# A change to a kernel

A Trainium2 kernel in raw Bass. Each change is traced through the code before it is run; then its result is given, and at the end why.

## The inputs

From the reference program:

~~~python
D_MODEL = 1024
BATCH = 1
SEQ = 512
DEPTH = 1
HEAD_DIM = 64
D_MIX = D_MODEL
A_HEADS = D_MIX // 2 // HEAD_DIM
A_KV = A_HEADS // 4
B_HEADS = D_MIX // 2 // HEAD_DIM
B_KV = B_HEADS // 4
D_A = A_HEADS * HEAD_DIM
D_B = B_HEADS * HEAD_DIM
KV_A = A_KV * HEAD_DIM
KV_B = B_KV * HEAD_DIM
N_HEADS_TOTAL = A_HEADS + B_HEADS
SWA_WINDOW = 128
ATTN_BLOCK = 128
CMP_LEN = 32
CMP_STRIDE = 16
CMP_HIDDEN = 256
SEL_LEN = 64
SEL_TOPK = 16
NSA_WINDOW = 512
NSA_Q_CHUNK = 32
N_NSA_BRANCHES = 3
N_BUCKETS = 32
MAX_DISTANCE = 128
FORCE_BONUS = 1e4
EPS = 1e-6
PROJ_SIZES = (D_A, KV_A, KV_A, D_A,
              D_B, KV_B, KV_B, KV_B, KV_B, KV_B, KV_B, D_B, B_HEADS * N_NSA_BRANCHES)
D_PROJ = sum(PROJ_SIZES)
CONV_WIDTH = D_MODEL
CONV_K = 3
RET_HEADS = 4
RET_QK_DIM = D_MODEL // RET_HEADS
RET_V_DIM = 2 * RET_QK_DIM
RET_QK = RET_HEADS * RET_QK_DIM
RET_V = RET_HEADS * RET_V_DIM
CHUNK = 128
ROPE_BASE = 10000.0
D_FF = -(-8 * D_MODEL // (3 * 256)) * 256
def setup_inputs(seed=0):
    out = dict(first_inputs(seed))
    for name, value in second_inputs(seed + 1).items():
        if name != "x":
            out[name + "_2"] = value
    return out
def setup_inputs(seed=0):
    import zlib
    import numpy as np
    out = dict(_drawn_inputs(seed))
    spreads = {}
    factors = {'b_ada': 8.0,
     'norm_gain': 3.95,
     'b_nsa_gate': 8.0,
     'q_gain_a': 8.0,
     'k_gain_a': 8.0,
     'sinks': 32.564,
     'q_gain_b': 8.0,
     'k_gain_cmp': 8.0,
     'k_gain_sel': 8.0,
     'k_gain_win': 8.0,
     'cmp_pos_k': 8.0,
     'w_cmp_k1': 3.727,
     'w_cmp_k2': 3.877,
     'rel_bias': 2.795,
     'g_ret_2': 14.527,
     'g_ffn_2': 5.334}
    for name, (base, spread) in spreads.items():
        noise = np.random.default_rng([zlib.crc32(name.encode()), seed]).standard_normal(out[name].shape)
        drawn = base * np.exp(spread * noise) if base else spread * noise
        out[name] = __import__('jax').numpy.asarray(drawn.astype(out[name].dtype))
    for name, factor in factors.items():
        out[name] = (out[name] * factor).astype(out[name].dtype)
    return out
~~~

## The kernel

This version passes the check below. Parts that the changes do not touch are left out, as marked.

~~~python
from contextlib import ExitStack
import numpy as np
import concourse.bass as bass
from concourse import mybir
F32 = mybir.dt.float32
F32R = mybir.dt.float32r
ACT = mybir.ActivationFunctionType
ALU = mybir.AluOpType
AX = mybir.AxisListType.X
P = 128
S = 512
NI = S // P
D = 1024
KT = D // P
SLOTS = 4
AHEAD = 2
HD = 64
EPS = 1e-6
BIG = 1e30
LINE = 384
NC_PAD = 32
CMP_T = 16
RET_HEADS = 4
STRIP = S + (NI - 1) * P
D_FF = 2816
FT = D_FF // P
KC, VC, KS, VS, KW, VW, KA, VA, QA, QB, ZA, ZB = 0, 1, 2, 3, 4, 5, 6, 7, 8, 12, 16, 20
ROW_OUTS = 6
ROW_COL = 1792
IN_COLS = [512, 640]
Q_COLS = [0, 1280]
Z_COLS = [768, 2560]
GB_COL = 3072
GA_COL, GR_COL = 9216, 10240
V_C, V_ADA, V_NORM, V_CONV, V_RET, V_MIX, V_FFN, V_FIN, V_GAIN = 0, 8, 32, 40, 64, 80, 88, 96, 104
N_VEC = 110
VEC_DMAS, SMALL_DMAS = 3, 26
X_ORDER = (6, 7, 0, 1, 2, 3, 4, 5)
X_ACT = 6
PHASE_OUTS = (16, 9, KT, 3 * KT, 2 * KT, 4 * RET_HEADS, 16 + KT, KT, KT, 2 * FT, KT)
PHASE_UNITS = (KT + 10, 9, KT, 3 * KT, 2 * KT, 8 * RET_HEADS, 16 + KT, 2 * KT, KT, 2 * FT, 3 * KT)
_, U_Z, U_WO, U_CONV, U_YA, U_QKV, U_GATE, U_YR, U_O, U_FF, U_DOWN = (
    sum(PHASE_UNITS[:n]) for n in range(len(PHASE_UNITS)))
_, O_Z, O_WO, O_CONV, O_YA, O_QKV, O_GATE, O_YR, O_O, O_FF, O_DOWN = (
    sum(PHASE_OUTS[:n]) for n in range(len(PHASE_OUTS)))
N_OUTS = sum(PHASE_OUTS)
U_KA, U_Q = KT, KT + 2
U_OF = U_Z - ZA
NORM_TILES = [QA, QA + 1, QA + 2, QA + 3, QB, QB + 1, QB + 2, QB + 3, KA, KS, KW]
NORM_GAINS = [0, 0, 0, 0, 1, 1, 1, 1, 2, 4, 5]
NORM_GROUPS = [(0, 4), (4, 8), (8, 11)]
STATS_IN = {(16, 1): (0, 1), (17, 0): (2,), (17, 1): (3,), (17, 2): (4, 5), (18, 0): (6,), (18, 1): (7,), (18, 2): (8,),
            (19, 0): (9,), (19, 1): (10,)}
HMS_AT = {17: 0, 18: 1, 19: 2}
CS_BANK = (4, 1)
CONVERT_AT = 61
GB_AT = 7
VAL_AT = 4
U_LAST = U_Z + 8
BCAST_AT = {18: (0, 1), 19: (2, 3), 20: (4, 5), 21: (6, 7), 22: (8,), 23: (9, 10)}
NORM_O = [O_WO, O_O, O_DOWN]
FIN_ORDER = (1, 2, 3, 0)
MIX_TILES = ((0,), (1, 2), (3, 4), (5,), (6,), (7,), (), ())
FFN_TILES = ((0, 1), (2, 3, 4), (5, 6, 7), ())
RS_BANK = [(O_QKV + j) % 4 for j in range(4)]
N_GROUPS = 3 * NI
N_ATT = 8 * N_GROUPS
STEPS = N_ATT + 9
TAIL_LAST = N_ATT + 5
class Step:
    def __init__(self, s):
        self.group, n = divmod(s, 8)
        self.i, self.branch = divmod(self.group, 3)
        self.j, self.g = divmod(n, 2)
        self.head = 4 * self.g + self.j
        blocks = self.i + 1 if self.branch else min(2, self.i + 1)
        self.width = P * blocks
        self.first_block = self.i + 1 - blocks
def norm_group(t):
    return [a <= t < b for a, b in NORM_GROUPS].index(True)
def att(s):
    return Step(s)
def tails_at(s):
    return [(i, half) for i in range(NI) for half in range(2)
            if s == (24 * i + 29 + half if i < NI - 1 else 24 * i + 13 + 16 * half)]
class Own:
    def __init__(self, eng, sem):
        self.eng, self.sem, self.base, self.n, self.it, self.per = eng, sem, 0, 0, None, 0
    def __call__(self, ins):
        ins.then_inc(self.sem, 1)
        self.n += 1
        return ins
    def wait(self):
        v = self.base + self.n
        self.eng.wait_ge(self.sem, v if self.it is None else self.it * self.per + v)
    def begin(self, it, per, first=0):
        self.base += self.n
        self.n, self.it, self.per = 0, it, per
        self.base -= first * per
        self.first = first
    def end(self, count):
        assert self.n == self.per, (self.n, self.per)
        self.base += self.first * self.per + count * self.per
        self.n, self.it = 0, None
def at(it, per, base):
    return base if it is None else it * per + base
def hybrid_block(nc, x, c, w_ada, b_ada, norm_gain, w_in, b_nsa_gate, q_gain_a, k_gain_a, sinks,
# ... lines 108 to 111 left out
    line_dram = nc.dram_tensor("bias_line", [16, 16, LINE], F32).ap()
    x1_dram = nc.dram_tensor("x1_spill", [P, KT, S], F32).ap()
    with ExitStack() as stack:
        KB = 1024
        BASE = 16512
        def sb(name, shape, kb, dt=F32):
            return nc.alloc_sbuf_tensor_at(name, shape, dt, offset=BASE + int(kb * KB))
        def sem(name):
            return stack.enter_context(nc.semaphore(name))
# ... lines 121 to 124 left out
        def const(name, shape, dt=F32):
            t = sb(name, shape, c_at[0] / KB, dt)
            c_at[0] += (int(np.prod(shape[1:])) * 4 + 31) // 32 * 32
            return t
# ... lines 129 to 132 left out
        ones1 = const("ones1", [P, 1])
        half_sel = const("half_select", [P, 2])
        minus_half = const("minus_half", [P, 1])
        csilu = const("csilu", [P, 8])
# ... lines 137 to 166 left out
        coef = const("coefficient", [P, 2, 8])
        assert c_at[0] <= 56 * KB, c_at
        cos_t = sb("cos", [P, S], 56)
        sin_t = sb("sin", [P, S], 58)
        R = 60
        x_t = sb("x_t", [P, KT, S], R + 131)
        x_tok = sb("x_tok", [P, NI, D], R)
        x_r = sb("x_rstd", [P, KT, S], R)
        t_h = sb("t_h", [P, 2, S], R + 95)
        ada = sb("w_ada_shift_scale", [P, 4, KT, 2, P], R + 16)
        ada_g = sb("w_ada_gate", [P, 2, 2, D], R + 112)
        acc = sb("ada_sum", [P, 2, 2, 2, P], R + 99)
        acc_g = sb("ada_sum_gate", [P, D], R + 44)
        line = sb("bias_lines", [P, LINE], 58)
        rel_wide = sb("rel_bias_wide", [97, 8, 16], R + 89)
        rs_row = sb("rstd_row", [P, S], R + 128)
        vec = sb("vec", [P, P], R + 93)
        vec2 = sb("vec2", [2 * CMP_T, P], R + 94)
        sqx = sb("sqx", [P, D], R + 83)
        onehot = sb("onehot", [97, LINE], R + 87)
        band_a = sb("band_a", [P, 8, 256], R)
        band_b = sb("band_b", [P, 8, S], R + 8)
        w1 = sb("w_cmp1", [P, CMP_T, 256], R + 24)
        shifted = sb("shifted", [P, 2, S], R + 40)
        xp = sb("cmp_in", [P, CMP_T, 2, NC_PAD], R + 44)
# ... lines 192 to 261 left out
        ps = nc.alloc_psum_tensor("ps", [P, 8, S], F32)
# ... lines 263 to 278 left out
        ada_in = [sem(f"ada_in{k}") for k in range(4)]
        nrm = {n: sem(n) for n in ("x_done xh_done xl_done xsq_done ss_done nst_mm ms_done rs_done nbc_mm rb_done t_done h_done l_done").split()}
        k_group0 = (ka0[:], proj[:, KC], proj[:, VC])
        def gate_of(branch):
            return gates[:].rearrange("p i (h b) -> p i h b", b=3)[:, :, :, branch]
        def pe_unit(pe, it, per, u, per_o, o, mov_hi, mov_lo, kts=KT, k0=0, first=True, last=True,
                    hi_sem=None, lo_sem=None, base=0, last_apart=False, hi_at=None,
                    between=None):
# ... lines 287 to 304 left out
        def loads_of(u):
            return u // SLOTS + 1
        def act_convert(act, it, per, u, kts=KT):
            slot = u % SLOTS
            act.wait_ge(raw_in[slot], at(it, 4 * per, 16 * loads_of(u)))
            if u >= SLOTS:
                act.wait_ge(unit_done, at(it, per, u - 3))
            act.activation(whi[:, slot, 0:kts], raw[:, slot, 0:kts], ACT.Copy).then_inc(hi_done, 1)
        def dve_convert(dve, it, per, u, kts=KT):
            slot = u % SLOTS
            dve.wait_ge(hi_done, at(it, per, u + 1))
            nc.vector.tensor_tensor(wlo[:, slot, 0:kts], raw[:, slot, 0:kts], whi[:, slot, 0:kts].bitcast(F32),
                                    ALU.subtract).then_inc(lo_done, 1)
        def heads_of(t, u, kk, order):
            return half_rows(t, u)[:, kk].rearrange(f"p ({order} d) -> p j g d", g=2, j=4)
        def act_convert_q(act, u):
            act.wait_ge(raw_in[u % SLOTS], 16 * loads_of(u))
            act.wait_ge(unit_done, u - 3)
            for kk in range(2):
                ins = act.activation(heads_of(whi, u, kk, "j g"), heads_of(raw, u, kk, "g j"), ACT.Copy)
            ins.then_inc(hi_done, 1)
        def dve_convert_q(dve, u):
            dve.wait_ge(hi_done, u + 1)
            for kk in range(2):
                ins = nc.vector.tensor_tensor(heads_of(wlo, u, kk, "j g"), heads_of(raw, u, kk, "g j"),
                                              heads_of(whi, u, kk, "j g").bitcast(F32), ALU.subtract)
            ins.then_inc(lo_done, 1)
        def convert_at(conv, conv_q, eng, u):
            if U_Q <= u < U_Z:
                conv_q(eng, u)
            else:
                conv(eng, None, 0, u, ROW_OUTS if u < KT else KT)
        def act_out(act, it, per, u, dst, o, func, scale=1.0):
            count = at(it, per, u + 1)
            apart(act, it)
            act.wait_ge(unit_done, count)
            act.activation(dst, ps[:, o % 4], func, scale=scale).then_inc(evac, 1)
        def apart(eng, it):
            if it is not None:
                eng.wait_ge(hi_done, 1)
        def half_rows(t, u):
            return t[:, u % SLOTS].rearrange("p k n -> p (k n)").rearrange("p (a n) -> p a n", a=2)
        def tile_of(t, it, per, n):
            if it is None:
                return t[:, n]
            return t[:, bass.ds(it * per + n, 1)].rearrange("p a n -> p (a n)")
        def act_at(t):
            return (t - 4) % FT
        def col_of(t, it, per, n):
            return t[:, n:n + 1] if it is None else t[:, bass.ds(it * per + n, 1)]
# ... lines 355 to 366 left out
        def _(sp):
            for first, src in ((V_C, c), (V_ADA, b_ada), (V_NORM, norm_gain)):
                n = src.shape[1] // P
                sp.dma_start(vec[first:first + n, :], src.rearrange("a (m p) -> (a m) p", p=P)).then_inc(m["vec_in"], 16)
            def load_ada(u):
                for part in range(2):
                    n = part * D + u * P
                    sp.dma_start(ada[:, u % 4, :, part], w_ada_v[:, :, n:n + P]).then_inc(ada_in[u % 4], 16)
            x_v = x[0].rearrange("(i p) d -> p i d", p=P)
            sp.dma_start(x_tok[:, 0:2], x_v[:, 0:2]).then_inc(m["x_in"], 16)
            sp.dma_start(x_tok[:, 2:4], x_v[:, 2:4]).then_inc(m["x_in2"], 16)
            load_ada(0)
            def load(it, per, u, src, kts=KT):
                slot = u % SLOTS
                if u >= SLOTS:
                    converted = at(it, per, u - 3)
                    apart(sp, it)
                    sp.wait_ge(hi_done, converted)
                    sp.wait_ge(lo_done, converted)
                sp.dma_start(raw[:, slot, 0:kts], src).then_inc(raw_in[slot], 16)
            def load_rows(u, src):
                sp.wait_ge(hi_done, u - 3)
                sp.wait_ge(lo_done, u - 3)
                sp.dma_start(half_rows(raw, u), src).then_inc(raw_in[u % SLOTS], 16)
            for u in range(KT):
                if u >= 4:
                    sp.wait_ge(m["ada_done"], u - 3)
                if u:
                    load_ada(u)
                if u >= SLOTS:
                    sp.wait_ge(hi_done, u - 3)
                    sp.wait_ge(lo_done, u - 3)
                block_rows = w_in_v[:, u, ROW_COL:ROW_COL + ROW_OUTS * P].rearrange("p (j n) -> p j n", n=P)
                sp.dma_start(raw[:, u % SLOTS, 0:ROW_OUTS], block_rows).then_inc(raw_in[u % SLOTS], 16)
            for n, a in enumerate(IN_COLS):
                load(None, 0, U_KA + n, w_in_v[:, :, a:a + P])
            for n in range(8):
                a, c2 = Q_COLS[n // 4], n % 4
                load_rows(U_Q + n, w_in_v[:, 2 * c2:2 * c2 + 2, a:a + 512])
                if n % 2 == 0:
                    rows2 = n // 2
                    if rows2 >= 2:
                        sp.wait_ge(m["adag_done"], rows2 - 1)
                    sp.dma_start(ada_g[:, rows2 % 2], w_ada_v[:, n:n + 2, 2048:3072]).then_inc(ada_in[rows2], 16)
            for n in range(9):
                z = min(n, 7)
                a = GB_COL + 24 - P if n == GB_AT else Z_COLS[z // 4] + (z % 4) * P
                load(None, 0, U_Z + n, w_in_v[:, :, a:a + P])
            def wide(n):
                return bass.ds(n, P)
            for k in range(KT):
                load(None, 0, U_WO + k, w_out_v[:, :, k * P:(k + 1) * P])
            for t in range(KT):
                for n, off in enumerate((0, 2048, 1024)):
                    load(None, 0, U_CONV + 3 * t + n, w_in2_v[:, :, off + t * P:off + (t + 1) * P])
            with sp.Fori(0, 4) as it:
                for t in range(2):
                    load(it, 4, U_YA + 2 * t, w_in2_v[:, :, wide(it * 256 + GA_COL + t * P)])
# ... lines 425 to 449 left out
            for n, i in enumerate(FIN_ORDER):
                sp.wait_ge(m["fin_a"], n + 1)
                sp.wait_ge(m["fin_d"], n + 1)
                sp.dma_start(out[0].rearrange("(i p) d -> p i d", p=P)[:, i], out_tok[:, i]).then_inc(m["out_done"], 16)
            sp.wait_ge(m["out_done"], 16 * NI)
        @block.gpsimd
        def _(pool):
# ... lines 457 to 482 left out
            own.wait()
            g.memset(ones1[:], 1.0).then_inc(m["consts"], 1)
            def rsqrt(dst, src, n, parts=P):
                return g.tensor_tensor(dst, src, minus_half[0:parts, :].to_broadcast([parts, n]), ALU.pow)
            pool.wait_ge(m["rms_in"], 1)
            rsqrt(rstd[:], msq[:], NI).then_inc(m["rms_rs"], 1)
            def small(dst, src, name):
                pool.dma_start(dst, src).then_inc(m[name], 16)
            def rows(dst, first, src):
                small(dst[first:first + src.shape[0], :], src, "small_in")
            for head, src in enumerate((q_gain_a, q_gain_b, k_gain_a, k_gain_cmp, k_gain_sel, k_gain_win)):
# ... lines 494 to 510 left out
            pool.dma_start(line_copies, line[:].unsqueeze(1).to_broadcast([P, 2, LINE])).then_inc(m["line_out"], 16)
            pool.wait_ge(m["ada_done"], KT)
            pool.wait_ge(m["hl_done"], KT)
            def load_w1(n, w):
                pool.dma_start(w1[:], w[0].rearrange("(q p) d -> p q d", p=P)).then_inc(m["w1_in"], 16)
# ... lines 516 to 539 left out
            def norm_rs(q):
                pool.wait_ge(nrm["ms_done"], q + 1)
                rsqrt(rstd[:], msq[:], NI).then_inc(nrm["rs_done"], 1)
# ... lines 543 to 548 left out
            g.iota(delta[:], [[1, STRIP]], base=-(NI - 1) * P, channel_multiplier=-1,
                   allow_small_or_imprecise_dtypes=True).then_inc(m["delta_done"], 1)
            pool.wait_ge(m["spill_done"], 16)
            for h in range(RET_HEADS):
# ... lines 553 to 567 left out
        def _(act):
            a = nc.scalar
            act.wait_ge(m["col_done"], 1)
            a.activation(csilu[:], col[:, V_C:V_C + 8], ACT.Silu).then_inc(m["csilu_done"], 1)
            for i in (0, 2):
                act.wait_ge(m["x_in" if i < 2 else "x_in2"], 16)
                if i:
                    act.wait_ge(m["sumsq_done"], 1)
                a.activation(sqx[:], x_tok[:, i], ACT.Square, accum_out=sumsq[:, i:i + 1]).then_inc(m["sumsq_done"], 1)
            for n, k in enumerate(X_ORDER[:X_ACT]):
                act.wait_ge(m["x_tr"], n + 1)
                a.activation(x_t[:, k], ps[:, k], ACT.Copy).then_inc(m["x_ev"], 1)
            def modulation(k):
                act.wait_ge(m["mod_mm"], k + 1)
                sums = ps[:, 6, 448 + 2 * k:450 + 2 * k]
                a.activation(mod[:, k:k + 1], sums[:, 0:1], ACT.Identity,
                             bias=col[:, V_ADA + k:V_ADA + k + 1]).then_inc(m["mod_done"], 1)
                a.activation(s1[:, k:k + 1], sums[:, 1:2], ACT.Identity, bias=mod[:, 8 + k:9 + k],
                             scale=col[:, V_NORM + k:V_NORM + k + 1]).then_inc(m["mod_done"], 1)
            def ada_products(u):
                act.wait_ge(ada_in[u % 4], 32 * (u // 4 + 1))
                act.wait_ge(m["mod_mm"], u - 1)
                for k in range(2):
                    a.activation(acc[:, u % 2, k], ada[:, u % 4, k], ACT.Copy,
                                 scale=csilu[:, k:k + 1]).then_inc(m["ada_first"], 1)
            act.wait_ge(m["rms_bc"], 1)
            a.activation(rs_row[:], ps[:, 7], ACT.Copy).then_inc(m["row_done"], 1)
            act_convert(act, None, 0, 0, ROW_OUTS)
            modulation(0)
            for k in range(KT):
                if k:
                    modulation(k)
                act.wait_ge(m["xr_done"], k + 1)
                act.wait_ge(m["mod_done"], 2 * k + 2)
                shift, scale = mod[:, k:k + 1], s1[:, k:k + 1]
                a.activation(h_hi[:, k], x_r[:, k], ACT.Identity, bias=shift, scale=scale).then_inc(m["hh_done"], 1)
                if k >= 2:
                    act.wait_ge(m["hl_done"], k - 1)
                a.activation(t_h[:, k % 2], x_r[:, k], ACT.Identity, bias=shift, scale=scale).then_inc(m["th_done"], 1)
                if k == 1:
                    act.wait_ge(m["line_mm"], 1)
                    a.activation(line[:], ps[:, 7, 0:LINE], ACT.Copy).then_inc(m["line_ev"], 1)
                if k == 0:
                    act_convert(act, None, 0, 1, ROW_OUTS)
                if k + 2 < KT:
                    ada_products(k + 2)
                act_convert(act, None, 0, k + AHEAD, ROW_OUTS if k + AHEAD < KT else KT)
            for o in range(ROW_OUTS):
                if o < ROW_OUTS - 1:
                    act.wait_ge(m["kv_mm"], o + 1)
                else:
                    act.wait_ge(unit_done, KT)
                a.activation(proj[:, o], ps[:, o], ACT.Copy).then_inc(evac, 1)
            for u in range(U_KA, U_Z):
                convert_at(act_convert, act_convert_q, act, u + AHEAD)
                if u < U_Q:
# ... lines 624 to 629 left out
            def square_head(t):
                if t >= 4:
                    act.wait_ge(m["st_mm"], t - 3)
                else:
                    act.wait_ge(evac, NORM_TILES[t] + 1)
                a.activation(proj[:, 20 + t % 4], proj[:, NORM_TILES[t]], ACT.Square).then_inc(m["sq_done"], 1)
            act.wait_ge(m["adag_done"], 4)
            for n in range(16, 24):
# ... lines 638 to 670 left out
                else:
                    act.wait_ge(m["csub_done"], 1)
                    a.activation(sc[:], sc[:], ACT.Exp, scale=-1.0).then_inc(m["cexp_done"], 1)
                    act_out(act, None, 0, n + U_OF, gb_t[:], n, ACT.Copy)
            act.wait_ge(m["ctr_mm"], 1)
            a.activation(pt[:, 0], ps[:, 2], ACT.Copy).then_inc(m["cpt_a"], 1)
            act.wait_ge(m["gb_add"], 1)
            a.activation(gates[:], gates[:], ACT.Exp, scale=-1.0).then_inc(m["gb_done"], 1)
            for n, t in enumerate((VA, VS, VW)):
                act.wait_ge(m["vt_mm"], n + 1)
# ... lines 681 to 709 left out
            def square(q, k, t, o):
                act.wait_ge(nrm["x_done"], q * KT + k + 1)
                a.activation(t[:, 2 + o % 2], x_t[:, k], ACT.Square).then_inc(nrm["xsq_done"], 1)
            def gain_round(q, k, gain, dst):
                act.wait_ge(nrm["x_done"], q * KT + k + 1)
                a.activation(dst[:, k], x_t[:, k], ACT.Copy, scale=col[:, gain + k:gain + k + 1]).then_inc(nrm["xh_done"], 1)
            def rows_out(q):
                act.wait_ge(nrm["nbc_mm"], q + 1)
                a.activation(rb[:, 0], ps[:, 5], ACT.Copy).then_inc(nrm["rb_done"], 1)
                a.activation(rb[:, 1], ps[:, 5], ACT.Square).then_inc(nrm["rb_done"], 1)
            def round_norm(q, k, dst, t):
                act.wait_ge(nrm["t_done"], q * KT + k + 1)
                a.activation(dst[:, k], t[:, k % 2], ACT.Copy).then_inc(nrm["h_done"], 1)
            for k in range(KT):
                act_convert(act, None, 0, U_WO + k + AHEAD)
# ... lines 725 to 737 left out
            for t in range(KT):
# ... lines 739 to 742 left out
                if t == 1:
                    act.wait_ge(m["lgt_done"], 1)
                    a.activation(lt[:, 1], lt[:, 0], ACT.Exp, scale=-1.0).then_inc(m["lgexp_done"], 1)
            act.wait_ge(m["spill_done"], 16)
            def ret_out(h):
                for t in range(4):
                    act.wait_ge(m["rpv_mm"], 4 * h + t + 1)
                    a.activation(ret[:, 4 * h + t], ps[:, 4 + t], ACT.Copy).then_inc(m["ret_ev"], 1)
            for h in range(RET_HEADS):
                for k in range(8):
# ... lines 753 to 763 left out
                    if k in (3, 5):
                        dst = q_hi if k == 3 else k_hi
                        act.wait_ge(m["rot_done"], 2 * h + (k - 1) // 2)
                        for t in range(2):
                            a.activation(dst[:, t], rot_o[:, t], ACT.Copy).then_inc(m["qkh_done"], 1)
                    if k == 6:
                        for j in range(4):
# ... lines 771 to 836 left out
                    square(2, t, tt, O_DOWN + t)
            act.wait_ge(nrm["rs_done"], 3)
            for n, i in enumerate(FIN_ORDER):
                act.wait_ge(m["fin_mm"], n + 1 if i else 2 * NI)
                a.activation(out_tok[:, i, 0:512], ps[:, 4 + i], ACT.Copy, scale=rstd[:, i:i + 1]).then_inc(m["fin_a"], 1)
        @block.vector
        def _(dve):
            v = nc.vector
            own = Own(dve, m["dve_own"])
            dve.wait_ge(m["col_t"], 1)
            v.tensor_copy(col[:, 0:V_CONV], ps[:, 7, 0:V_CONV]).then_inc(m["col_done"], 1)
            def ada_sum(u, ks):
                if ks[0] == 0:
                    dve.wait_ge(ada_in[u % 4], 32 * (u // 4 + 1))
                for k in ks:
                    dst, src = acc[:, u % 2, k % 2], ada[:, u % 4, k]
                    if k < 2 and u < 2:
                        v.tensor_scalar(dst, src, csilu[:, k:k + 1], None, ALU.mult).then_inc(m["ada_step"], 1)
                    if k < 2:
                        continue
                    if k < 4 and u >= 2:
                        dve.wait_ge(m["ada_first"], 2 * (u - 2) + k - 1)
                    else:
                        dve.wait_ge(m["ada_step"], 8 * u + k - 1 if u < 2 else 6 * u + k + 1)
                    v.scalar_tensor_tensor(out=dst, in0=src, scalar=csilu[:, k:k + 1], in1=dst, op0=ALU.mult,
                                           op1=ALU.add).then_inc(m["ada_step"], 1)
                if ks[-1] == KT - 1:
                    dve.wait_ge(m["ada_step"], 8 * u + 8 if u < 2 else 6 * u + 10)
                    v.tensor_tensor(acc[:, u % 2, 0], acc[:, u % 2, 0], acc[:, u % 2, 1], ALU.add).then_inc(m["ada_done"], 1)
            dve.wait_ge(m["csilu_done"], 1)
            own(v.scalar_tensor_tensor(out=mod[:, 8:16], in0=col[:, V_ADA + 8:V_ADA + 16], scalar=1.0,
                                       in1=col[:, V_NORM:V_NORM + 8], op0=ALU.add, op1=ALU.mult))
            for i in (1, 3):
                dve.wait_ge(m["x_in" if i < 2 else "x_in2"], 16)
                own.wait()
                own(v.tensor_tensor_reduce(t_h[:].rearrange("p a n -> p (a n)"), x_tok[:, i], x_tok[:, i], 1.0, 0.0, ALU.mult,
                                           ALU.add, sumsq[:, i:i + 1]))
            own.wait()
            dve.wait_ge(m["sumsq_done"], 2)
            v.tensor_scalar(msq[:], sumsq[:], 1.0 / D, EPS, ALU.mult, ALU.add).then_inc(m["rms_in"], 1)
            for n, k in enumerate(X_ORDER[X_ACT:]):
                dve.wait_ge(m["x_tr"], X_ACT + n + 1)
                v.tensor_copy(x_t[:, k], ps[:, k]).then_inc(m["x_ev2"], 1)
            ada_sum(0, range(KT))
            def x_rstd(k):
                dve.wait_ge(m["row_done"], 1)
                at_k = X_ORDER.index(k)
                if at_k < X_ACT:
                    dve.wait_ge(m["x_ev"], at_k + 1)
                else:
                    dve.wait_ge(m["x_ev2"], at_k - X_ACT + 1)
                v.tensor_tensor(x_r[:, k], x_t[:, k], rs_row[:], ALU.mult).then_inc(m["xr_done"], 1)
            x_rstd(0)
            dve_convert(dve, None, 0, 0, ROW_OUTS)
            ada_sum(1, range(KT))
            dve_convert(dve, None, 0, 1, ROW_OUTS)
            for u in range(KT):
                if u and u < KT - 1:
                    ada_sum(u + 1, range(KT))
                dve.wait_ge(m["th_done"], u + 1)
                v.tensor_tensor(h_lo[:, u], t_h[:, u % 2], h_hi[:, u].bitcast(F32), ALU.subtract).then_inc(m["hl_done"], 1)
                if u < KT - 1:
                    x_rstd(u + 1)
                dve_convert(dve, None, 0, u + 2, ROW_OUTS if u + 2 < KT else KT)
            dve.wait_ge(m["small_in"], 16 * SMALL_DMAS)
            own(v.tensor_scalar(nsink[:], nsink[:], -1.0, None, ALU.mult))
            for u in range(U_KA, U_Z):
                convert_at(dve_convert, dve_convert_q, dve, u + AHEAD)
                if u == U_KA:
                    dve.wait_ge(m["col_t"], 2)
                    own(v.tensor_copy(col[:, V_CONV:N_VEC], ps[:, 7, V_CONV:N_VEC]))
# ... lines 908 to 912 left out
                if c is not None:
                    dve.wait_ge(ada_in[c], 64 + 16)
                    for k in (2 * c, 2 * c + 1):
                        src = ada_g[:, c % 2, k % 2]
                        if k == 0:
                            own(v.tensor_scalar(acc_g[:], src, csilu[:, 0:1], None, ALU.mult))
                            continue
                        own.wait()
                        if k and k % 2 == 0:
                            dve.wait_ge(m["adag_done"], c)
                        ins = v.scalar_tensor_tensor(out=acc_g[:], in0=src, scalar=csilu[:, k:k + 1],
                                                     in1=acc_g[:], op0=ALU.mult, op1=ALU.add)
                        if k % 2 == 0:
# ... lines 926 to 1038 left out
            def compressed_branch(i):
                dve.wait_ge(m["co_mm"], i + 1)
                v.tensor_tensor(ob[:, i].rearrange("p (h d) -> p h d", h=8),
                                ps[:, 4 + i].rearrange("p (h d) -> p h d", h=8),
                                ccoef[:, i].unsqueeze(2).to_broadcast([P, 8, HD]), ALU.mult).then_inc(m["co_done"], 1)
            for s in range(STEPS):
                if s < N_ATT:
                    u = att(s)
                    G = s // 8
# ... lines 1048 to 1131 left out
            def norm_ms(q):
                dve.wait_ge(nrm["nst_mm"], q + 1)
                v.tensor_scalar(msq[:], ps[:, 4, 0:NI], 1.0 / D, EPS, ALU.mult, ALU.add).then_inc(nrm["ms_done"], 1)
            def norm_tile(q, k, gain, t):
                if k == 0:
                    dve.wait_ge(nrm["rb_done"], 2 * q + 2)
                if k >= 2:
                    dve.wait_ge(nrm["l_done"], q * KT + k - 1)
                v.scalar_tensor_tensor(out=t[:, k % 2], in0=x_t[:, k], scalar=col[:, gain + k:gain + k + 1], in1=rb[:, 0],
                                       op0=ALU.mult, op1=ALU.mult).then_inc(nrm["t_done"], 1)
            def norm_rest(q, k, t, lo, hi):
                dve.wait_ge(nrm["h_done"], q * KT + k + 1)
                v.tensor_tensor(lo[:, k], t[:, k % 2], hi[:, k].bitcast(F32), ALU.subtract).then_inc(nrm["l_done"], 1)
# ... lines 1145 to 1227 left out
                def rotate(x):
                    for n, (x0, x1, op) in enumerate(((cos_t, sin_t, ALU.subtract), (sin_t, cos_t, ALU.add))):
                        if n:
                            own.wait()
                        own(v.tensor_tensor(rot_t[:, 0], x[:, 0], x0[:], ALU.mult))
                        own(v.tensor_tensor(rot_t[:, 1], x[:, 1], x1[:], ALU.mult))
                        own.wait()
                        ins = v.tensor_tensor(rot_o[:, n], rot_t[:, 0], rot_t[:, 1], op)
                        if n == 0:
                            own(ins)
                        else:
                            ins.then_inc(m["rot_done"], 1)
                def rest(hi, lo, base):
                    for t in range(2):
                        dve.wait_ge(m["qkh_done"], 4 * h + base + t + 1)
                        v.tensor_tensor(lo[:, t], rot_o[:, t], hi[:, t].bitcast(F32), ALU.subtract).then_inc(m["qkl_done"], 1)
                def p_mult(j):
                    if j >= 2:
                        dve.wait_ge(m["pl_done"], 4 * h + j - 1)
                    dve.wait_ge(m["rs_mm"], 4 * h + j + 1)
                    cut = (NI - 1 - j) * P
                    v.scalar_tensor_tensor(out=p_f[:, j % 2], in0=ps[:, RS_BANK[j]], scalar=0.0625,
                                           in1=strip[:, cut:cut + S], op0=ALU.mult, op1=ALU.mult).then_inc(m["pm_done"], 1)
                def p_rest(j):
                    dve.wait_ge(m["ph_done"], 4 * h + j + 1)
                    v.tensor_tensor(p_lo[:, j], p_f[:, j % 2], p_hi[:, j].bitcast(F32), ALU.subtract).then_inc(m["pl_done"], 1)
# ... lines 1254 to 1283 left out
                        def v_rest(j):
                            dve.wait_ge(m["vh_done"], 4 * h + j + 1)
                            v.scalar_tensor_tensor(out=v_lo[:, j], in0=ps[:, 4 + j], scalar=v_mean[:, j:j + 1],
                                                   in1=v_hi[:, j].bitcast(F32), op0=ALU.add,
                                                   op1=ALU.subtract).then_inc(m["vl_done"], 1)
# ... lines 1289 to 1309 left out
                        def ret_rest(t):
                            dve.wait_ge(m["rh_done"], 4 * h + t + 1)
                            v.tensor_tensor(ret_lo[:, 4 * h + t], (val2, val3)[t % 2][:],
                                            ret_hi[:, 4 * h + t].bitcast(F32), ALU.subtract).then_inc(m["rl_done"], 1)
# ... lines 1314 to 1386 left out
        def _(pe):
            def trans(dst, src, parts=P):
                return pe.transpose(dst, src, ident[0:parts, 0:parts])
            def blk(i):
                return slice(i * P, (i + 1) * P)
            def row_on_half(g, bank, cols, src, parts=P):
                wide = src.to_broadcast([parts, HD])
                if g == 0:
                    return trans(ps[0:HD, bank, cols], wide, parts)
                return pe.matmul(ps[HD:P, bank, cols], wide, ident[0:parts, 0:parts], start=True, stop=True)
            pe.wait_ge(m["consts"], 1)
            pe.wait_ge(m["vec_in"], VEC_DMAS * 16)
# ... lines 1399 to 1404 left out
                    if i == NI - 1:
                        mm.then_inc(m["x_tr"], 1)
            def rows_bc(bank):
                for i in range(NI):
                    mm = trans(ps[:, bank, blk(i)], rstd[:, i:i + 1].to_broadcast([P, P]))
                return mm
            def column_sums(bank, src, n, first=0):
                for q in range(n):
                    mm = pe.matmul(ps[:, bank, q:q + 1], src[:, blk(first + q)], ones1[:],
                                   start=True, stop=True)
                return mm
            def mod_sums(u):
                pe.wait_ge(m["ada_done"], u + 1)
                for part in range(2):
                    mm = pe.matmul(ps[:, 6, 448 + 2 * u + part:449 + 2 * u + part], acc[:, u % 2, 0, part], ones1[:],
                                   start=True, stop=True)
                mm.then_inc(m["mod_mm"], 1)
            pe.wait_ge(m["x_ev"], 2)
            pe.wait_ge(m["rms_rs"], 1)
            rows_bc(7).then_inc(m["rms_bc"], 1)
            mod_sums(0)
            for u in range(KT):
                pe.wait_ge(hi_done, u + 1)
                pe.wait_ge(m["hh_done"], u + 1)
                if u == KT - 1:
                    pe.wait_ge(lo_done, u + 1)
                passes = ((whi, h_hi), (wlo, h_hi), (whi, h_lo))
                if u < KT - 1:
                    for n, (w, h) in enumerate(passes):
                        if n == 1:
                            pe.wait_ge(lo_done, u + 1)
# ... lines 1436 to 1438 left out
                        for j in range(ROW_OUTS):
                            if u == 0 and n == 0:
                                at_j = X_ORDER.index(j)
                                if at_j < X_ACT:
                                    pe.wait_ge(m["x_ev"], at_j + 1)
                                else:
                                    pe.wait_ge(m["x_ev2"], at_j - X_ACT + 1)
                            mm = pe.matmul(ps[:, j], w[:, u % SLOTS, j], h[:, u], start=u == 0 and n == 0, stop=False)
                else:
                    for j in range(ROW_OUTS):
# ... lines 1449 to 1458 left out
                if u == 0:
# ... lines 1460 to 1462 left out
                    pe.matmul(ps[:, 7, 0:LINE], rel_wide[:].rearrange("p c h -> p (c h)"), onehot[:], start=True,
                              stop=True).then_inc(m["line_mm"], 1)
            pe.wait_ge(m["line_ev"], 1)
            pe.wait_ge(m["small_in"], SMALL_DMAS * 16)
# ... lines 1467 to 1491 left out
            def head_stats(t):
                pe.wait_ge(m["sq_done"], t + 1)
                for i in range(NI):
                    mm = pe.matmul(ps[:, 4, 8 * t + 2 * i:8 * t + 2 * i + 2], proj[:, 20 + t % 4, blk(i)], half_sel[:],
                                   start=True, stop=True)
                mm.then_inc(m["st_mm"], 1)
            def cmp_hidden(n, c0):
                for c in range(2):
                    for q in range(CMP_T):
                        mm = pe.matmul(ps[:, 7, c0 + 64 * c:c0 + 64 * c + 64], w1[:, q, blk(c)],
                                       xp[:, q].rearrange("p g n -> p (g n)"), start=q == 0, stop=q == CMP_T - 1)
                mm.then_inc(m["c1_mm"], 1)
            def compressed_scores():
                pe.wait_ge(m["qk_done"], 8)
                pe.wait_ge(m["kcmp_done"], 2)
                pe.wait_ge(m["hms_done"], 3)
                pe.wait_ge(evac, O_Z + 6)
                for i in range(NI):
                    for j in range(4):
                        c = (i % 2) * 256 + j * 2 * NC_PAD
                        mm = pe.matmul(ps[:, CS_BANK[i // 2], c:c + 2 * NC_PAD], proj[:, QB + j, blk(i)],
                                       kcz[:].rearrange("p g n -> p (g n)"), start=True, stop=True)
                mm.then_inc(m["cs_mm"], 1)
            def stats_in(n, part):
                for t in STATS_IN.get((n, part), ()):
                    if t in (4, 8):
                        pe.wait_ge(m["hms_done"], t // 4)
                    head_stats(t)
            for n in range(16, 24):
# ... lines 1521 to 1532 left out
                if n == 18:
                    pe.wait_ge(m["kcsq_done"], 1)
                    pe.matmul(ps[0:NC_PAD, 7, 448:450], kc_sq[:], half_sel[:], start=True, stop=True).then_inc(m["kst_mm"], 1)
                if n == 20:
                    pe.wait_ge(m["krs_done"], 1)
# ... lines 1538 to 1561 left out
            def before_attention(part):
                if part == 0:
# ... lines 1564 to 1572 left out
                    return
                pe.wait_ge(m["qk_done"], len(NORM_TILES))
                pe.wait_ge(m["vbd_done"], 8)
                for n, t in enumerate((VA, VS, VW)):
# ... lines 1577 to 1580 left out
            def compressed_out():
                pe.wait_ge(m["cpt_a"], 1)
                pe.wait_ge(m["cpt_d"], 1)
                pe.wait_ge(m["gb_add"], 1)
                pe.wait_ge(m["vt_ev"], 3)
                for i in range(NI):
                    for g in range(2):
                        mm = pe.matmul(ps[:, 4 + i, 256 * g:256 * g + 256], pt[:, g, blk(i)], vbd[:, g], start=True, stop=True)
                    mm.then_inc(m["co_mm"], 1)
            def out_unit(tokens, parts):
                slot = U_WO % SLOTS
                for n in parts:
                    w, y = ((whi, y_hi), (wlo, y_hi), (whi, y_lo))[n]
                    for k in range(KT):
                        mm = pe.matmul(ps[:, O_WO % 4, tokens], w[:, slot, k], y[:, k, tokens],
                                       start=n == 0 and k == 0, stop=n == 2 and k == KT - 1)
                return mm
            def early_out(part):
                if part == 0:
                    pe.wait_ge(hi_done, U_WO + 1)
                    pe.wait_ge(lo_done, U_WO + 1)
                    pe.wait_ge(m["yl_done"], 2 * (NI - 1))
                    out_unit(slice(0, S - P), (0,))
                else:
                    out_unit(slice(0, S - P), (1, 2))
            for s in range(STEPS):
                if s < N_ATT:
# ... lines 1608 to 1614 left out
                    pe.matmul(ps[:, 1 - s % 2, 0:u.width], proj[:, q, blk(u.i)],
                              keys[:, u.first_block * P:u.first_block * P + u.width],
                              start=True, stop=True).then_inc(m["s_mm"], 1)
                    if s == 0:
                        compressed_out()
# ... lines 1620 to 1656 left out
            def norm_sums(q, scratch):
                pe.wait_ge(nrm["ss_done"], q * (KT + 1) + KT + 1)
                for i in range(NI):
                    mm = pe.matmul(ps[:, 4, i:i + 1], scratch[:, 4, blk(i)], ones1[:], start=True, stop=True)
                mm.then_inc(nrm["nst_mm"], 1)
            def norm_rows(q):
                pe.wait_ge(nrm["rs_done"], q + 1)
                rows_bc(5).then_inc(nrm["nbc_mm"], 1)
# ... lines 1665 to 1697 left out
            def scores(h):
                pe.wait_ge(m["qkl_done"], 4 * h + 4)
                for j in range(4):
                    for n, (k, q) in enumerate(((k_hi, q_hi), (k_lo, q_hi), (k_hi, q_lo))):
                        for t in range(2):
                            mm = pe.matmul(ps[:, RS_BANK[j]], k[:, t, blk(j)], q[:, t], start=n == 0 and t == 0,
                                           stop=n == 2 and t == 1)
                    mm.then_inc(m["rs_mm"], 1)
            def read_out(h):
                for t in range(4):
                    for n, (w, p) in enumerate(((v_hi, p_hi), (v_lo, p_hi), (v_hi, p_lo))):
                        for j in range(NI):
                            if t == 0:
                                pe.wait_ge(m[("ph_done", "vl_done", "pl_done")[n]], 4 * h + j + 1)
                                if n == 0:
                                    pe.wait_ge(m["vl_done"], 4 * h + 1)
                                    pe.wait_ge(m["vh_done"], 4 * h + j + 1)
                            mm = pe.matmul(ps[:, 4 + t], w[:, j, blk(t)], p[:, j], start=n == 0 and j == 0,
                                           stop=n == 2 and j == NI - 1)
                    mm.then_inc(m["rpv_mm"], 1)
# ... lines 1718 to 1766 left out
            def back(half, i):
                for k in range(4):
                    mm = trans(ps[:, 4 * (1 - half) + i, blk(k)], y_out[:, 4 * half + k, blk(i)])
                mm.then_inc(m["fin_mm"], 1)
# ... lines 1771 to 1780 left out
_INS = ['x', 'c', 'w_ada', 'b_ada', 'norm_gain', 'w_in', 'b_nsa_gate', 'q_gain_a', 'k_gain_a', 'sinks', 'q_gain_b',
# ... lines 1782 to 1784 left out
_OUTS = [((1, S, D), 'float32')]
# ... lines 1786 to 1798 left out
def rope_tables():
    pos = np.arange(S, dtype=np.float32)
    freqs = np.power(np.float32(10000.0), -np.arange(0, 256, 2, dtype=np.float32) / np.float32(256))
    ang = (pos[None, :] * freqs[:, None].astype(np.float32)).astype(np.float32)
    return np.cos(ang).astype(np.float32), np.sin(ang).astype(np.float32)
def kernel(**inputs):
# ... lines 1805 to 1812 left out
    for name, value in [(name, inputs[name]) for name in _INS] + shape_only:
        a = _np.ascontiguousarray(value)
        arrays[f"in_{name}_dram"] = a
        args.append(nc.dram_tensor(f"in_{name}_dram", a.shape, _mybir.dt.from_np(a.dtype), kind="ExternalInput").ap())
    for i, (shape, dtype) in enumerate(_OUTS):
        dt = _mybir.dt.from_np(_np.dtype(dtype))
        args.append(nc.dram_tensor(f"out_{i}_dram", shape, dt, kind="ExternalOutput").ap())
# ... lines 1820 to 1823 left out
~~~

## The check

Each version is built for the chip and then run in the instruction-level simulator with its race detector on. The run must end, and the outputs must be finite and agree with the reference within bounds. A version can fail by a data race, a semaphore race, a deadlock, NaN or inf, wrong values, a read of memory that it has not written, or a refusal by the build. The simulator fills memory that was never written with NaN and refuses most reads of bytes that still belong to an earlier tile.

## Change 1, to the kernel above

~~~diff
--- before.py
+++ after.py
@@ -37,6 +37,7 @@
 VEC_DMAS, SMALL_DMAS = 3, 26
 X_ORDER = (6, 7, 0, 1, 2, 3, 4, 5)
 X_ACT = 6
+FIRST_ACT = (3, 2)
 PHASE_OUTS = (16, 9, KT, 3 * KT, 2 * KT, 4 * RET_HEADS, 16 + KT, KT, KT, 2 * FT, KT)
 PHASE_UNITS = (KT + 10, 9, KT, 3 * KT, 2 * KT, 8 * RET_HEADS, 16 + KT, 2 * KT, KT, 2 * FT, 3 * KT)
 _, U_Z, U_WO, U_CONV, U_YA, U_QKV, U_GATE, U_YR, U_O, U_FF, U_DOWN = (
@@ -176,6 +177,7 @@
         ada = sb("w_ada_shift_scale", [P, 4, KT, 2, P], R + 16)
         ada_g = sb("w_ada_gate", [P, 2, 2, D], R + 112)
         acc = sb("ada_sum", [P, 2, 2, 2, P], R + 99)
+        acc_a = sb("ada_products", [P, 3, 2, P], R + 103)
         acc_g = sb("ada_sum_gate", [P, D], R + 44)
         line = sb("bias_lines", [P, LINE], 58)
         rel_wide = sb("rel_bias_wide", [97, 8, 16], R + 89)
@@ -579,7 +581,7 @@
                 a.activation(x_t[:, k], ps[:, k], ACT.Copy).then_inc(m["x_ev"], 1)
             def modulation(k):
                 act.wait_ge(m["mod_mm"], k + 1)
-                sums = ps[:, 6, 448 + 2 * k:450 + 2 * k]
+                sums = ps[:, 5:7, 448] if k == 0 else ps[:, 6, 448 + 2 * k:450 + 2 * k]
                 a.activation(mod[:, k:k + 1], sums[:, 0:1], ACT.Identity,
                              bias=col[:, V_ADA + k:V_ADA + k + 1]).then_inc(m["mod_done"], 1)
                 a.activation(s1[:, k:k + 1], sums[:, 1:2], ACT.Identity, bias=mod[:, 8 + k:9 + k],
@@ -590,8 +592,15 @@
                 for k in range(2):
                     a.activation(acc[:, u % 2, k], ada[:, u % 4, k], ACT.Copy,
                                  scale=csilu[:, k:k + 1]).then_inc(m["ada_first"], 1)
+            def first_products(u):
+                act.wait_ge(ada_in[u], 32)
+                if u:
+                    act.wait_ge(m["mod_mm"], u)
+                for k in range(FIRST_ACT[u]):
+                    a.activation(acc_a[:, k], ada[:, u, k], ACT.Copy, scale=csilu[:, k:k + 1]).then_inc(m["ada_first"], 1)
             act.wait_ge(m["rms_bc"], 1)
             a.activation(rs_row[:], ps[:, 7], ACT.Copy).then_inc(m["row_done"], 1)
+            first_products(0)
             act_convert(act, None, 0, 0, ROW_OUTS)
             modulation(0)
             for k in range(KT):
@@ -608,6 +617,7 @@
                     act.wait_ge(m["line_mm"], 1)
                     a.activation(line[:], ps[:, 7, 0:LINE], ACT.Copy).then_inc(m["line_ev"], 1)
                 if k == 0:
+                    first_products(1)
                     act_convert(act, None, 0, 1, ROW_OUTS)
                 if k + 2 < KT:
                     ada_products(k + 2)
@@ -846,23 +856,21 @@
             dve.wait_ge(m["col_t"], 1)
             v.tensor_copy(col[:, 0:V_CONV], ps[:, 7, 0:V_CONV]).then_inc(m["col_done"], 1)
             def ada_sum(u, ks):
-                if ks[0] == 0:
-                    dve.wait_ge(ada_in[u % 4], 32 * (u // 4 + 1))
-                for k in ks:
-                    dst, src = acc[:, u % 2, k % 2], ada[:, u % 4, k]
-                    if k < 2 and u < 2:
+                dve.wait_ge(ada_in[u % 4], 32 * (u // 4 + 1))
+                steps = sum(KT - n for n in FIRST_ACT[:u]) + 6 * max(u - 2, 0)
+                for n, k in enumerate(ks):
+                    dst, src = acc[:, u % 2, n % 2], ada[:, u % 4, k]
+                    if n < 2 and u < 2:
                         v.tensor_scalar(dst, src, csilu[:, k:k + 1], None, ALU.mult).then_inc(m["ada_step"], 1)
-                    if k < 2:
                         continue
-                    if k < 4 and u >= 2:
-                        dve.wait_ge(m["ada_first"], 2 * (u - 2) + k - 1)
+                    if n < 2:
+                        dve.wait_ge(m["ada_first"], sum(FIRST_ACT) + 2 * (u - 2) + n + 1)
                     else:
-                        dve.wait_ge(m["ada_step"], 8 * u + k - 1 if u < 2 else 6 * u + k + 1)
+                        dve.wait_ge(m["ada_step"], steps + n - 1)
                     v.scalar_tensor_tensor(out=dst, in0=src, scalar=csilu[:, k:k + 1], in1=dst, op0=ALU.mult,
                                            op1=ALU.add).then_inc(m["ada_step"], 1)
-                if ks[-1] == KT - 1:
-                    dve.wait_ge(m["ada_step"], 8 * u + 8 if u < 2 else 6 * u + 10)
-                    v.tensor_tensor(acc[:, u % 2, 0], acc[:, u % 2, 0], acc[:, u % 2, 1], ALU.add).then_inc(m["ada_done"], 1)
+                dve.wait_ge(m["ada_step"], steps + len(ks))
+                v.tensor_tensor(acc[:, u % 2, 0], acc[:, u % 2, 0], acc[:, u % 2, 1], ALU.add).then_inc(m["ada_done"], 1)
             dve.wait_ge(m["csilu_done"], 1)
             own(v.scalar_tensor_tensor(out=mod[:, 8:16], in0=col[:, V_ADA + 8:V_ADA + 16], scalar=1.0,
                                        in1=col[:, V_NORM:V_NORM + 8], op0=ALU.add, op1=ALU.mult))
@@ -877,7 +885,7 @@
             for n, k in enumerate(X_ORDER[X_ACT:]):
                 dve.wait_ge(m["x_tr"], X_ACT + n + 1)
                 v.tensor_copy(x_t[:, k], ps[:, k]).then_inc(m["x_ev2"], 1)
-            ada_sum(0, range(KT))
+            ada_sum(0, range(FIRST_ACT[0], KT))
             def x_rstd(k):
                 dve.wait_ge(m["row_done"], 1)
                 at_k = X_ORDER.index(k)
@@ -888,11 +896,11 @@
                 v.tensor_tensor(x_r[:, k], x_t[:, k], rs_row[:], ALU.mult).then_inc(m["xr_done"], 1)
             x_rstd(0)
             dve_convert(dve, None, 0, 0, ROW_OUTS)
-            ada_sum(1, range(KT))
+            ada_sum(1, range(FIRST_ACT[1], KT))
             dve_convert(dve, None, 0, 1, ROW_OUTS)
             for u in range(KT):
                 if u and u < KT - 1:
-                    ada_sum(u + 1, range(KT))
+                    ada_sum(u + 1, range(2, KT))
                 dve.wait_ge(m["th_done"], u + 1)
                 v.tensor_tensor(h_lo[:, u], t_h[:, u % 2], h_hi[:, u].bitcast(F32), ALU.subtract).then_inc(m["hl_done"], 1)
                 if u < KT - 1:
@@ -1414,10 +1422,23 @@
                                    start=True, stop=True)
                 return mm
             def mod_sums(u):
+                products = FIRST_ACT[u] if u < 2 else 0
+                out = [ps[:, 5 + part, 448:449] if u == 0 else ps[:, 6, 448 + 2 * u + part:449 + 2 * u + part]
+                       for part in range(2)]
+                if u == 0:
+                    pe.wait_ge(m["x_ev2"], KT - X_ACT)
+                    pe.wait_ge(m["ada_first"], products)
+                    for part in range(2):
+                        for k in range(products):
+                            pe.matmul(out[part], acc_a[:, k, part], ones1[:], start=k == 0, stop=False)
                 pe.wait_ge(m["ada_done"], u + 1)
+                if u == 1:
+                    pe.wait_ge(m["ada_first"], sum(FIRST_ACT))
                 for part in range(2):
-                    mm = pe.matmul(ps[:, 6, 448 + 2 * u + part:449 + 2 * u + part], acc[:, u % 2, 0, part], ones1[:],
-                                   start=True, stop=True)
+                    if u == 1:
+                        for k in range(products):
+                            pe.matmul(out[part], acc_a[:, k, part], ones1[:], start=k == 0, stop=False)
+                    mm = pe.matmul(out[part], acc[:, u % 2, 0, part], ones1[:], start=products == 0, stop=True)
                 mm.then_inc(m["mod_mm"], 1)
             pe.wait_ge(m["x_ev"], 2)
             pe.wait_ge(m["rms_rs"], 1)
~~~

### Trace

1. The hunks, in diff order.
- `FIRST_ACT = (3, 2)`: the number of products ACT takes for units 0 and 1.
- `acc_a`: new SBUF buffer at R+103, [P, 3, 2, P] fp32, 3 KiB per partition.
- `modulation(0)`: reads `ps[:, 5:7, 448]`, one column in each of banks 5 and 6.
- `first_products(u)` on ACT: waits `ada_in[u]` and, for u=1, `mod_mm`; reads `ada` slot u; writes `acc_a`; increments `ada_first`. Called before convert 0, and in k == 0 before convert 1.
- `ada_sum` on DVE: new counts on `ada_step` and `ada_first`, and a shorter k range.
- Three call sites: ranges 3..7, 2..7 and, for later units, 2..7.
- `mod_sums` on PE: accumulates `acc_a` and `acc`; unit 0 writes banks 5 and 6, unit 1 bank 6; new waits on `x_ev2` and `ada_first`.

2. Space for `acc_a`. `acc` is 2·2·2·128·4 = 4096 bytes, R+99 to R+103, so `acc_a` takes R+103 to R+106. Among the printed buffers, `t_h` ends at R+99, `ada_g` starts at R+112 and `rs_row` at R+128. Lines 192 to 261 are left out, so overlays declared there cannot be checked. No printed buffer of this phase overlaps.

3. `ada_step` counts. Unit 0 has five ks: two `tensor_scalar` and three `scalar_tensor_tensor`, with `steps` = 0. At n=2 the wait is 1, which is the write of n=0; at n=4 it is 3, the write of n=2; the closing wait is 5. Unit 1 has `steps` = 8-3 = 5 and six increments, ending at 11. Unit 2 has `steps` = 5+6 = 11, ending at 17. Unit 7 has 11+30 = 41, ending at 47. Every count names the previous writer of the same half of `acc`.

4. `ada_first` counts. ACT's order is three from unit 0, two from unit 1, then two each from `ada_products(2)` onward. The wait for u=2, n=0 is 5+0+1 = 6, the first product of unit 2; n=1 gives 7. For u=7, n=1 it is 5+10+2 = 17, the last. In unit 2, n=0 is k=2 and adds onto ACT's k=0 product in `acc[:, 0, 0]`. All eight terms are covered for units 0, 1 and later.

5. PSUM for unit 0. Does PE overwrite x in bank 5 before evacuation? `X_ORDER[6:]` is (4, 5), copied by DVE, and `pe.wait_ge(m["x_ev2"], KT - X_ACT)` waits for 2. Bank 6 is first in `X_ORDER`, and `x_ev` ≥ 2 is waited for. Unit 0's groups lie in two banks, so neither `start` clears the other's bits before the later `acc` matmul adds with `start=False`. The Trainium skill's PSUM page says a start clears bits over the whole bank, and here no other start falls in either bank between the two loops.

6. Bank 5 is next used by the row outputs, `ps[:, j]` with j=5. PE first waits `hh_done` ≥ 1; ACT issues that activation after `mod_done` ≥ 2, so both reads of the sums have finished. In unit 1 each part's group finishes before the other starts in bank 6. `ps[:, 5:7, 448]` is [P, 2] with a free step of 512, and `sums[:, 0:1]` and `[:, 1:2]` pick banks 5 and 6. Legal.

7. `acc_a` reuse. `first_products(1)` overwrites entries 0 and 1 after `mod_mm` ≥ 1, the last matmul of unit 0, which follows all reads in PE order. PE reads unit 1's after `ada_first` ≥ 5. `csilu` on ACT: `rms_bc` follows `rms_rs`, which follows DVE's `rms_in`, issued after DVE waited on `csilu_done`, so its write has landed.

8. Deadlock question. PE in `mod_sums(0)` waits for `ada_first` 3; ACT reaches it after `rms_bc`, which PE issues just before. `first_products(1)` needs only `mod_mm` 1, already needed by `modulation(0)`. The call of `mod_sums(1)` is in left-out lines, but ACT's printed path to `first_products(1)` needs only unit 0's sums and `x_rstd(0)`. No cycle shows.

9. Reuse of `ada` slots. ACT now reads `ada[:, 0, 0..2]` and `ada[:, 1, 0..1]`. Who frees these slots? SP's loop says `if u >= 4: sp.wait_ge(m["ada_done"], u - 3)`, then `load_ada(u)` writes `ada[:, u % 4, :, part]`, every k. For u=4 that is slot 0 after `ada_done` ≥ 1.
Before the change DVE read all eight k of unit 0 itself, so `ada_done` 1 covered every reader. For u ≥ 2 it still does, because DVE waits for both ACT products on `ada_first`. In the new unit 0, the n < 2 path takes `tensor_scalar` and `continue`, with no wait on `ada_first`. Hence `ada_done` 1 can come before ACT reads k = 0, 1, 2.

10. Can another path order it? On DVE, waits before `ada_sum(0)`, those on its own semaphore apart, are `col_t`, `csilu_done`, `x_in`, `x_in2`, `sumsq_done` and `x_tr`; all precede `first_products(0)` on ACT. The `row_done` wait comes in `x_rstd(0)`, after `ada_sum(0)`, and is itself before the products. On SP, u = 0..3 wait for nothing, and for u=4 the `hi_done` ≥ 1 wait stands after `load_ada(4)`. The loop is fully printed. PE's `ada_first` wait does not reach SP before that load. So the DMA write of slot 0 and ACT's read are unordered.

11. Slot 1 likewise. `load_ada(5)` waits `ada_done` ≥ 2; SP has then also seen `hi_done` ≥ 1 and `lo_done` ≥ 1 from u=4. `first_products(1)` comes after convert 0 and before convert 1, so `hi_done` ≥ 1 does not cover it, while `hi_done` ≥ 2 would. `ada_sum(1)` does not wait on `ada_first` either, and `dve_convert` 1 comes after it. A second unordered pair.

12. Weighing. Counts, PSUM groups and `acc_a` reuse hold on the printed lines. The fault met first is the missing order between ACT's reads of `ada` slot 0 and SP's `load_ada(4)`, with slot 1 behind it. It is absent from the semaphores on every schedule, whether or not the bytes actually change in time. The forecast is a data race on `ada`.

Verdict before the run: it fails with a data race (chance of passing: 6 in 100).

### Result

The version failed with a data race.

~~~text
RaceCondition: Single-core race (core 0)
WRITE(w_ada_shift_scale_97) without proper synchronization with prior op READ(w_ada_shift_scale_97) which is Activation instruction #11, but this WRITE is only synchronized with Activation instructions through #3. The current op is SDMA packets on HWDGE queue of SP (qSPDynamicHW) engines 0,1,2,3,4,5,6,7,8,9,10,11,12,13,14,15 (#17 on engine 0).
Prior Instruction I-1174 : ACT Activation wait:S[ada_in0]>=32 out=[dt.float32@ada_products_100_set:[[768, 128], [1, 256]]] in=[dt.float32@w_ada_shift_scale_97_set:[[8192, 128], [1, 256]], 0, dt.float32@csilu_59_set:[[8, 128], [1, 1]], 0] func=ActivationFunctionType.Copy  update:S[ada_first]++1
Current Instruction I-205 :  SP DMACopy wait:S[ada_done]>=1 out=[dt.float32@w_ada_shift_scale_97_set:[[8192, 128], [256, 8], [1, 128]]] in=[dt.float32@in_w_ada_dram_set+512:[[3072, 128], [393216, 8], [1, 128]]] queue=qSPDynamicHW mode=Copy oob_is_err=True cce_op=AluOpType.bypass single_packet=False ant_dge_precooked=True  update:S[ada_in0]+=16
~~~

## Trying a fix

Steps 9 and 10 found this. The message's write is `load_ada(4)`, waiting only for `ada_done` ≥ 1; its read is Activation #11, from `first_products(0)`, while the write is ordered through #3. SP must wait for `ada_first` 3, and 5 for step 11's slot 1, without delaying `ada_done`.

~~~diff
--- before.py
+++ after.py
@@ -394,4 +394,6 @@
                 if u >= 4:
                     sp.wait_ge(m["ada_done"], u - 3)
+                    if u - 4 < len(FIRST_ACT):
+                        sp.wait_ge(m["ada_first"], sum(FIRST_ACT[:u - 3]))
                 if u:
                     load_ada(u)
~~~

Before `load_ada(4)` and `load_ada(5)`, SP waits for `ada_first` 3 and 5, the last products of units 0 and 1; later slots have only readers that `ada_done` covers. No new cycle shows: those products need only the first loads and `mod_mm` 1. The remaining risk is a fault hidden behind this one, chiefly a left-out buffer that overlaps `acc_a` at R+103, or the left-out call of `mod_sums(1)`. The patch itself weighs strongly towards passing. Chance of passing: 87 in 100.

The patched version passed the check.

The pass confirms that the two `ada_first` waits cure the race in the simulator (the patched version was not run on a chip). The slot 1 wait was not tested alone. The overlap of these reloads with ACT's reads is given up; DVE could instead wait on `ada_first` before its closing sum. The forecast's "those products need only the first loads and `mod_mm` 1" is false: ACT also passes `rms_bc`, `xr_done` and convert 0's `raw_in` first.

## Why change 1 failed

The rule that decides the case is that a slot's reload must follow the last read of every reader; it comes from the code and the message. Before change 1, DVE read all eight blocks of units 0 and 1 itself, which protected the slots. The Trainium skill's overview says engines synchronize only through semaphores, so a chip could load new weights under ACT's reads; whether timing exposes it was not run.

The trace in hindsight. Step 9 decided it, finding that `ada_done` 1 "can come before ACT reads k = 0, 1, 2", and step 10 ruled out any other path; both hold. The message settles slot 0. Step 11's slot 1 pair is not named there; the code supports it, and the patched version orders it with `ada_first` ≥ 5 at u = 5. The pass also leaves the waits of steps 3 and 4 and the PSUM groups of step 5 without objection in the simulator. Step 2 rested partly on left-out buffers and step 8 on the left-out call of `mod_sums(1)`; the passing run raised nothing against either. Step 8's two claims of "needs only" are false as written: `first_products(1)` also waits for `ada_in[1]` ≥ 32, and convert 0, which ACT issues before it, waits for `raw_in`. Both are counted up by early loads, so its finding of no cycle is not changed.

To carry over. When part of a buffer's reads moves to another engine, check every reload of that buffer: its wait must cover the new reader's last read, either directly or through a chain of waits that starts after that read.
